# A change to a kernel

A Trainium2 kernel in raw Bass. Each change is traced through the code before it is run; then its result is given, and at the end why.

## The inputs

From the reference program:

~~~python
D_MODEL = 1024
BATCH = 1
SEQ = 256
DEPTH = 2
N_META = 16
BLOCK = 128
PAD = BLOCK - N_META
ROPE_THETA = 10000.0
NORM_EPS = 1e-6
MASK_VALUE = -1e30
MLA_HEADS = 8
MLA_Q_LORA = 256
MLA_KV_LORA = 128
MLA_NOPE = 64
MLA_ROPE = 32
MLA_V = 64
MLA_QK = MLA_NOPE + MLA_ROPE
SB_HEADS = 8
SB_HEAD_DIM = 64
DIFF_HEADS = 4
DIFF_HEAD_DIM = 64
DIFF_V_DIM = 2 * DIFF_HEAD_DIM
N_BRANCHES = 3
MLA_OUT = MLA_HEADS * MLA_V
SB_OUT = SB_HEADS * SB_HEAD_DIM
DIFF_QK = DIFF_HEADS * 2 * DIFF_HEAD_DIM
DIFF_OUT = DIFF_HEADS * DIFF_V_DIM
BRANCH_WIDTH = MLA_OUT + SB_OUT + DIFF_OUT
D_FF = 4 * D_MODEL
IN_SIZES = (MLA_Q_LORA, MLA_KV_LORA, MLA_ROPE,
            SB_OUT, SB_OUT, SB_OUT,
            DIFF_QK, DIFF_QK, DIFF_OUT,
            N_BRANCHES * D_MODEL)
IN_COLS = sum(IN_SIZES)
GRID_W = 64
CTX_LEN = 256
N_MIXERS = 4
MIX_RET, MIX_NAT, MIX_POOL, MIX_SWA = 0, 1, 2, 3
N_RET = len(range(MIX_RET, DEPTH, N_MIXERS))
N_NAT = len(range(MIX_NAT, DEPTH, N_MIXERS))
def setup_inputs(seed=0):
    out = dict(first_inputs(seed))
    for name, value in second_inputs(seed + 1).items():
        if name != "x":
            out[name + "_2"] = value
    return out
def setup_inputs(seed=0):
    import zlib
    import numpy as np
    out = dict(_drawn_inputs(seed))
    spreads = {}
    factors = {'ln1_g': 2.728,
     'mla_cq_norm_g': 8.0,
     'mla_ckv_norm_g': 8.0,
     'mla_q_norm_g': 8.0,
     'mla_k_norm_g': 8.0,
     'diff_q_norm_g': 5.307,
     'diff_k_norm_g': 5.942,
     'diff_lambda': 3.595,
     'diff_out_norm_g': 5.27,
     'gate_b': 8.0,
     'b_mod_2': 8.0,
     'norm_g_2': 8.0,
     'ret_gn_g_2': 8.0,
     'nat_rpb_2': 64.0,
     'final_norm_g_2': 8.575}
    for name, (base, spread) in spreads.items():
        noise = np.random.default_rng([zlib.crc32(name.encode()), seed]).standard_normal(out[name].shape)
        drawn = base * np.exp(spread * noise) if base else spread * noise
        out[name] = jnp.asarray(drawn.astype(out[name].dtype))
    for name, factor in factors.items():
        out[name] = (out[name] * factor).astype(out[name].dtype)
    return out
~~~

## The kernel

This version passes the check below. Parts that the changes do not touch are left out, as marked.

~~~python
from contextlib import ExitStack, contextmanager
import math
import numpy as np
import concourse.bass as bass
from concourse import mybir
F32 = mybir.dt.float32
F32R = mybir.dt.float32r
ACT = mybir.ActivationFunctionType
ALU = mybir.AluOpType
AX = mybir.AxisListType.X
P = 128
D = 1024
NC = D // P
NX, NM, NCTX = 256, 16, 256
T1 = NX + NM
T2 = NX + NCTX
# ... lines 17 to 22 left out
RH, RQK, RV = 4, 256, 512
NH, GW = 16, 64
# ... lines 25 to 28 left out
RAW, AHEAD, BANKS = 4, 3, 4
# ... lines 30 to 42 left out
R_COS, R_SIN, R_A, R_B, R_F, R_G = 0, 256, 512, 1024, 1536, 2048
R_WIN = 2560
R_N = R_WIN + GW
PL = 52
(P_LN1, P_LN2, P_CQ, P_CKV, P_MQ, P_MK, P_DQ, P_DK, P_LAM, P_DO, P_GB) = (0, 8, 16, 18, 19, 20, 21, 22, 23, 27, 28)
P_C = DEPTH * PL
P_BMOD = P_C + 2 * NC
P_NG = P_BMOD + DEPTH * MODT
P_GN = P_NG + DEPTH * 3 * NC
P_DEC = P_GN + RH * RV // P
P_FG = P_DEC + 2 * RH
P_N = P_FG + NC
# ... lines 55 to 61 stand in the diff
UNIT_FILLS, SPREAD_FILL = len(UNIT_FILL) + 1, (4, 9, 14, 19)
assert UNIT_FILLS + len(SPREAD_FILL) == 16
UNIT_LAG = 2
BRANCH_ORDER = ((0, 0), (0, 1), (1, 0), (0, 2), (1, 1), (1, 2)) + tuple((mp, br) for mp in (2, 3) for br in range(3))
DIFF_LEAD, DIFF_FILL = 2, (1, 2, 1, 1)
GATE_ORDER = tuple(range(2 * NC, 3 * NC)) + tuple(range(2 * NC))
def up_tile(i):
    return i + sum(f < i for f in UP_FILL)
def parts(n, cuts):
    at = (0,) + cuts + (n,)
    return [(a, b - a) for a, b in zip(at, at[1:])]
# ... lines 73 to 76 left out
class Count:
    def __init__(self):
        self.static, self.reg, self.per, self.entry = 0, None, 0, 0
    def add(self, n=1):
        self.static += n
# ... lines 82 to 84 left out
    def slot(self, n, ahead=0):
        assert self.reg is None or self.per % n == 0
        return (self.static + ahead) % n
    def round(self, n):
        s = self.static // n
        return s if self.reg is None or not self.per else self.reg * (self.per // n) + s
class Lane:
    def __init__(self, eng):
        self.eng = eng
        self.panel, self.split, self.tile = Count(), Count(), Count()
        self.seen = {}
    def count(self, sem):
        return self.seen.setdefault(sem.name, Count())
    def take(self, sem, n=1, lag=0):
        c = self.count(sem)
        c.add(n)
        if c.reg is not None or c.static > lag:
            self.eng.wait_ge(sem, c.value(lag))
    def settle(self, sem):
        c = self.count(sem)
        if c.reg is not None or c.static:
            self.eng.wait_ge(sem, c.value())
# ... lines 107 to 119 left out
def build_program(nc, t):
    ctx = ExitStack()
    with ctx:
# ... lines 123 to 129 left out
        def sem(name):
            return ctx.enter_context(nc.semaphore(name))
        h = sb("h", NC * T2)
        xhi_at = place[0]
        xhi, xlo = sb("xhi", NC * T2, F32R), sb("xlo", NC * T2, F32R)
# ... lines 135 to 139 left out
        sq = sb("sq", 2 * T2)
        tmp = sb("tmp", 2 * T2)
# ... lines 142 to 147 left out
        sm = sb("small", 64)
# ... lines 149 to 152 left out
        def ar(name, at, floats, dt=F32):
            assert at + floats <= AW, (name, at + floats)
            return nc.alloc_sbuf_tensor_at(name, [P, floats], dt, offset=arena0 + 4 * at)
# ... lines 156 to 172 left out
        macc = ar("macc", AW - 1024, 1024)
        assert o + 2624 <= AW - 1024
        gates = ar("gates", 0, 16 * T1)
        gates_h = nc.alloc_sbuf_tensor_at("gates_h", [P, 7 * T1], F32, offset=xhi_at + 4 * NC * T1)
        gates_l = nc.alloc_sbuf_tensor_at("gates_l", [P, T1], F32, offset=xhi_at + 4 * (NC * T2 + NC * T1))
        mrg = ar("mrg", 20 * T1, 4 * T1)
        mhi, mlo = ar("mhi", 26 * T1, 8 * T1, F32R), ar("mlo", 34 * T1, 8 * T1, F32R)
        assert 42 * T1 <= outs1
        fhi, flo = ar("fhi", 0, FF1 * T1, F32R), ar("flo", FF1 * T1, FF1 * T1, F32R)
        ghi, glo = ar("ghi", 0, FF2 * T2, F32R), ar("glo", FF2 * T2, FF2 * T2, F32R)
        qk2 = ar("qk2", 0, RH * 4 * T2)
        v2 = ar("v2", 8192, 4 * RH * RV)
# ... lines 185 to 190 stand in the diff
        vn = ar("vn", 6144, 4 * D)
        nhi, nlo = ar("nhi", 10240, 8 * NX, F32R), ar("nlo", 12288, 8 * NX, F32R)
        bia = ar("bia", 14336, 2 * 384)
        nsc = ar("nsc", 19072, 3 * 512)
        npt = ar("npt", 19072 + 3 * 512, 2 * 512)
        def gate_at(i):
            return (gates, i * T1) if i < 16 else (gates_h, (i - 16) * T1) if i < 23 else (gates_l, 0)
        ps = ctx.enter_context(nc.psum_tensor("ps", [P, 8 * 512], F32))
        def bank(b, lo=0, hi=512, p0=0, p1=P):
            return ps[p0:p1, b * 512 + lo:b * 512 + hi]
        landed = [sem(f"panel_landed{i}") for i in range(RAW)]
        mod_landed = [sem(f"mod_panel_landed{i}") for i in range(2)]
        bias_in = [sem(f"bias_landed{i}") for i in range(2)]
        bank_free = [sem(f"bank_evacuated{i}") for i in range(BANKS)]
        const_in, tables_in, small_in, up_in, ctx_in, rtab_in, out_in, bias_made = (
            sem(n) for n in ("constants_landed", "tables_landed", "x_landed", "mla_up_weights_landed", "context_landed", "retention_tables_landed", "output_stored", "bias_by_column_stored"))
        hi_split, lo_split, panel_done, tile_done, mod_done = (
            sem(n) for n in ("weights_hi_split", "weights_lo_split", "panel_products_done", "tile_inside_panel_done", "mod_panel_products_done"))
        eps_set, silu_c, mod2_ready, mod_step = (sem(n) for n in ("eps_set", "silu_c_ready", "gains_and_gates_ready", "modulation_steps"))
        acc_ready, sc_used, gate_ready = sem("squares_accumulated"), sem("attention_scores_masked"), sem("gates_ready")
        diag_ready, rs_spread = sem("inverse_rms_on_diagonals"), sem("inverse_rms_on_all_partitions")
        sq_ready, stat_done, root_done, rs_ready, nx_ready, nhi_ready, nlo_ready = (
            sem(n) for n in ("squares_ready", "square_sums_done", "roots_done", "inverse_rms_ready", "normed_ready", "normed_hi_ready", "normed_lo_ready"))
        part_d, part_hi, part_lo = (sem(n) for n in ("hidden_ready", "hidden_hi_ready", "hidden_lo_ready"))
        dstep, astep = sem("dve_step"), sem("act_step")
        low_sq, low_ps, low_rs, low_inv, low_b, low_out, up_done, kr_ready = (
            sem("low_rank_" + n) for n in ("squares", "square_sums", "roots", "inverse_roots", "roots_broadcast", "normed", "up_products", "rope_key_copied"))
        u_sq, u_x, u_ps, u_rot, u_rs, u_inv, u_b, u_out = (
            sem("head_norm_" + n) for n in ("squares", "gained", "products", "rotation_read", "roots", "inverse_roots", "broadcast", "done"))
        s_ready, sm_ready, e_ready, p_ready, pt_ready, ptc_ready, ptm_ready, o_ready, ohi_ready, olo_ready = (
            sem("attention_" + n) for n in ("scores", "row_maxima", "exps", "probs", "transposed", "transposed_copied", "meta_transposed_copied", "out", "out_hi", "out_lo"))
        z_ready, ln_ready, soft_ready, cum_ready, arg_ready, stick_ready = (
            sem("stick_" + n) for n in ("scores_copied", "log", "softplus", "suffix_sums", "exponent", "weights"))
        lam_prod, lam_ps, lam_e, do_sq, do_ps, do_rs, do_inv, do_b, do_out = (
            sem("diff_" + n) for n in ("lambda_products", "lambda_sums", "lambda_exps", "out_squares", "out_square_sums", "out_roots", "out_inverse_roots", "out_roots_broadcast", "out_normed"))
        dk_e, rope_ready, r_arg, r_e, r_s, r_p, r_o, r_mu, r_cen, r_sq, r_var, r_rs, r_gn = (
# ... lines 227 to 232 stand in the diff
        def width1(layer):
            return NX if layer == DEPTH - 1 else T1
        def wait_tiles(lane):
            for b in range(BANKS):
                k = (lane.tile.static - b + BANKS - 1) // BANKS
                if k > 0:
                    lane.eng.wait_ge(bank_free[b], k)
        def wait_tile(lane, n):
            lane.eng.wait_ge(bank_free[n % BANKS], n // BANKS + 1)
# ... lines 242 to 247 left out
        def _(sp):
# ... lines 249 to 251 left out
            for s in range(2):
                sp.dma_start(raw[:, s * PW:(s + 1) * PW], t["panels"][s, :, :]).then_inc(landed[s], 16)
            sp.dma_start(con[:, C_ROW:C_N], t["con"][:, C_ROW:C_N]).then_inc(tables_in, 16)
            for s in range(2, RAW):
                sp.dma_start(raw[:, s * PW:(s + 1) * PW], t["panels"][s, :, :]).then_inc(landed[s], 16)
            trips = n_panels // RAW - 1
            with sp.Fori(0, trips) as i:
                for s in range(RAW):
                    sp.wait_ge(panel_done, i * RAW + (s + 1))
                    sp.dma_start(raw[:, s * PW:(s + 1) * PW],
                                 t["panels"][bass.ds(i * RAW + (RAW + s), 1), :, :].rearrange("a p n -> p (a n)")).then_inc(landed[s], 16)
            for s in range(n_panels % RAW):
                sp.wait_ge(panel_done, trips * RAW + s + 1)
                sp.dma_start(raw[:, s * PW:(s + 1) * PW], t["panels"][(trips + 1) * RAW + s, :, :]).then_inc(landed[s], 16)
# ... lines 266 to 270 left out
        def _(pool):
# ... lines 272 to 275 left out
            def mod_group(g, last=False):
# ... lines 277 to 335 left out
        def _(pe):
            lane = Lane(pe)
            ones, ident = con[:, C_ONES:C_ONES + P], con[:, C_ID:C_ID + P]
            def three(out, w_hi, w_lo, x_hi, x_lo, start, stop):
                pe.matmul(out, w_hi, x_hi, start=start, stop=False)
                pe.matmul(out, w_hi, x_lo, start=False, stop=False)
                return pe.matmul(out, w_lo, x_hi, start=False, stop=stop)
            def panel():
                s = lane.panel.slot(RAW)
                lane.panel.add()
                pe.wait_ge(lo_split, lane.panel.value())
                return (lambda u, n=P: whi[:, s * PW + u * P:s * PW + u * P + n],
                        lambda u, n=P: wlo[:, s * PW + u * P:s * PW + u * P + n])
            def new_bank():
                b, r = lane.tile.slot(BANKS), lane.tile.round(BANKS)
                if not isinstance(r, int) or r > 0:
                    pe.wait_ge(bank_free[b], r)
                lane.tile.add()
                return b
            def mod_group():
                b = new_bank()
                lane.take(mod_step, MS)
                for j in range(4):
                    for s in range(2):
                        last = pe.matmul(bank(b, 2 * j + s, 2 * j + s + 1), macc[:, s * 512 + j * P:s * 512 + (j + 1) * P], ones[:, 0:1], start=True, stop=True)
                last.then_inc(mod_done, 1)
            def first_tiles(T, w):
# ... lines 363 to 365 left out
                for k, j in order:
                    if j == 0:
                        lane.take(nlo_ready)
                    wh, wl = pans[j]
# ... lines 370 to 372 left out
            def tiles(n, x_hi, x_lo, T, w, first=False, mod_at=(), mod_first=False):
                if mod_first:
                    mod_group()
                for i, (_, count) in enumerate(parts(n, mod_at)):
                    if i:
                        mod_group()
                    tiles_run(count, x_hi, x_lo, T, w, first and i == 0)
            def tiles_run(n, x_hi, x_lo, T, w, first):
# ... lines 381 to 383 left out
                def one():
                    b = new_bank()
                    wh, wl = panel()
# ... lines 387 to 400 left out
            def feature(T):
                b = new_bank()
                wh, wl = panel()
# ... lines 404 to 406 left out
            def token_quarter(banks, q, tok, w):
                wh, wl = panel()
                for kk in range(2):
                    k = 2 * q + kk
                    for b, (c0, n) in zip(banks, tok):
                        xh, xl = xhi[:, k * w + c0:k * w + c0 + n], xlo[:, k * w + c0:k * w + c0 + n]
                        out = bank(b, 0, 512, 0, n)
                        pe.matmul(out, xh, wh(4 * kk, 512), start=(k == 0), stop=False)
                        pe.matmul(out, xl, wh(4 * kk, 512), start=False, stop=False)
                        last = pe.matmul(out, xh, wl(4 * kk, 512), start=False, stop=(k == NC - 1))
                last.then_inc(panel_done, 1)
            def token_tiles(groups, tok, w):
                for _ in range(groups):
                    banks = [new_bank() for _ in tok]
                    for q in range(4):
                        token_quarter(banks, q, tok, w)
# ... lines 423 to 435 left out
            def residual_tiles(K, x_hi, x_lo, T, w, norm=None, mod_after=(), ready=None):
                norm = T if norm is None else norm
                u = 0
                for m in range(NC):
                    b = new_bank()
                    for k in range(K):
                        if m == 0 and ready is not None and k in (0, K - 2, K - 1):
                            lane.take(ready, 1 if k else K - 2)
                        if u == 0:
                            wh, wl = panel()
# ... lines 446 to 548 left out
            for layer in range(DEPTH):
# ... lines 550 to 652 left out
                def branch(mp, br):
                    wh, wl = panel()
# ... lines 655 to 659 left out
                    last.then_inc(panel_done, 1)
# ... lines 661 to 669 left out
                for mp, br in BRANCH_ORDER[2:]:
                    if (mp, br) == (0, 2):
                        lane.take(olo_ready, DH)
                    branch(mp, br)
                    if br == 2 and mp in MOD_BRANCH:
                        mod_group()
                residual_tiles(NC, mhi, mlo, T, T1, ready=part_lo)
                tiles(FF1, xhi, xlo, T, T1, first=True, mod_at=MOD_TILES, mod_first=True)
                residual_tiles(FF1, fhi, flo, T, T1, norm=T1 if layer < DEPTH - 1 else T2, mod_after=MOD_FF, ready=part_lo)
            def swiglu_pe(T, norm=None, mod=False, mod_after=()):
                tiles(2 * FF2, xhi, xlo, T, T2, first=True, mod_at=MOD_TILES2 if mod else ())
                residual_tiles(FF2, ghi, glo, T, T2, norm=norm, mod_after=mod_after, ready=part_lo)
# ... lines 682 to 690 stand in the diff
                            q = (r * 4 + kk) * T2
                            k = (r * 4 + 2 + kk) * T2
# ... lines 693 to 725 stand in the diff
                tiles(8, xhi, xlo, NX, T2, first=True)
                tiles(8, xhi, xlo, T2, T2)
                token_tiles(2, [(i * P, P) for i in range(4)], T2)
                wait_tiles(lane)
                def nat_scores(u):
                    hh, tt = divmod(u, 2)
                    p0, c = 64 * (hh % 2), hh // 2
                    if u >= 4:
                        pe.wait_ge(n_sc, u - 3)
                    pe.matmul(bank(u % 4), qn[p0:p0 + 64, c * NX + tt * P:c * NX + (tt + 1) * P], kn[p0:p0 + 64, c * T2:(c + 1) * T2], start=True, stop=True).then_inc(n_s, 1)
                def nat_values(u):
                    hh, tt = divmod(u, 2)
# ... lines 738 to 763 left out
        def _(act):
            lane = Lane(act)
            def split():
                if lane.split.reg is None and lane.split.static >= n_panels:
                    return
                s = lane.split.slot(RAW)
                act.wait_ge(landed[s], (lane.split.round(RAW) + 1) * 16)
                act.activation(whi[:, s * PW:(s + 1) * PW], raw[:, s * PW:(s + 1) * PW], ACT.Copy).then_inc(hi_split, 1)
                lane.split.add()
            def next_panel(before=None):
                lane.panel.add()
                act.wait_ge(panel_done, lane.panel.value())
                if before:
                    before()
                split()
            def panels(n, body=None, extra=(), tiles_each=1, first=0):
                trips, rest = divmod(n, 4)
                if trips:
                    with lane.loop(trips, [(lane.panel, 4), (lane.split, 4), (lane.tile, 4 * tiles_each)] + [(lane.count(s), 4 * k) for s, k in extra]) as i:
                        for j in range(4):
                            next_panel()
                            if body:
                                body(i * 4 + (first + j))
                            lane.tile.add(tiles_each)
                for j in range(rest):
                    next_panel()
                    if body:
                        body(first + trips * 4 + j)
                    lane.tile.add(tiles_each)
            def col(tens, i, w, n):
                return tens[:, i * w:i * w + n] if isinstance(i, int) else tens[:, bass.ds(i * w, n)]
# ... lines 795 to 844 left out
            for layer in range(DEPTH):
# ... lines 846 to 849 left out
                first = lane.tile.static
# ... lines 851 to 881 left out
                def filler(n):
# ... lines 883 to 888 left out
                    if n < 8:
                        b = lane.tile.slot(BANKS)
                        dst = (sbq, sbk)[n // 4]
# ... lines 892 to 1049 left out
                def squared(i, lag=2):
                    b = lane.tile.slot(BANKS)
                    act.wait_ge(bank_free[b], lane.tile.round(BANKS) + 1)
                    lane.take(part_lo, lag=lag)
                    act.activation(sq[:, (b % 2) * T2:(b % 2) * T2 + T], tmp[:, (b % 2) * T2:(b % 2) * T2 + T], ACT.Square).then_inc(part_d, 1)
# ... lines 1055 to 1076 left out
            def swiglu(layer, j, T, norm_=None, mod=False, mod_after=()):
                norm(T, shifts(layer, j, T), then=ACT.Silu)
                def pair(i):
                    next_panel()
                    b = lane.tile.slot(BANKS)
                    act.activation(tmp[:, (b // 2) * T2:(b // 2) * T2 + T], bank(b, 0, T), ACT.Silu).then_inc(bank_free[b], 1)
# ... lines 1083 to 1086 left out
                    act.activation(col(ghi, i, T2, T), sq[:, (b // 2) * T2:(b // 2) * T2 + T], ACT.Copy).then_inc(part_hi, 1)
# ... lines 1088 to 1093 left out
            def block2():
                lane.take(mod2_ready)
                swiglu(0, 0, T2, None, True, MOD_FF2)
                act.dma_start(rtab[:, :], t["rtab"]).then_inc(rtab_in, 16)
                norm(T2, shifts(0, 1, T2))
                act.activation(sm[:, 0:8], par[:, P_DEC:P_DEC + 2 * RH], ACT.Abs).then_inc(astep, 1)
                lane.take(astep)
                act.activation(sm[:, 8:16], sm[:, 0:8], ACT.Exp, scale=-1.0).then_inc(dk_e, 1)
                def qk_copy(i0):
                    def body(i):
                        b = lane.tile.slot(BANKS)
                        hd, c = divmod(i, 2)
                        act.activation(qk2[:, (hd * 4 + i0 + c) * T2:(hd * 4 + i0 + c + 1) * T2], bank(b), ACT.Copy, scale=1.0 if i0 == 0 else RQK ** -0.5).then_inc(bank_free[b], 1)
                    return body
                for i0 in (0, 2):
                    for i in range(8):
                        lane.tile.add(i0 * 4 + i in MOD_TILES_R)
# ... lines 1111 to 1116 stand in the diff
                    def evacuate():
# ... lines 1118 to 1133 stand in the diff
                    for c in range(4):
                        b = lane.tile.slot(BANKS)
                        lane.take(r_o)
                        act.activation(qk2[:, (r * 4 + c) * T2:(r * 4 + c + 1) * T2], bank(b), ACT.Copy).then_inc(bank_free[b], 1)
                        lane.tile.add()
                    for c in range(4):
# ... lines 1140 to 1159 stand in the diff
                swiglu(1, 0, T2, mod=True, mod_after=MOD_FF3)
                act.dma_start(rtab[:, :], t["rtab"]).then_inc(rtab_in, 16)
                norm(T2, shifts(1, 1, T2))
                def q_copy(i):
                    b = lane.tile.slot(BANKS)
                    act.activation(col(qn, i, NX, NX), bank(b, 0, NX), ACT.Copy, scale=64 ** -0.5).then_inc(bank_free[b], 1)
                panels(8, q_copy)
                def k_copy(i):
                    b = lane.tile.slot(BANKS)
                    act.activation(col(kn, i, T2, T2), bank(b), ACT.Copy).then_inc(bank_free[b], 1)
                panels(8, k_copy)
                for g in range(2):
                    for _ in range(3):
                        next_panel()
                    def evacuate():
                        for tt in range(4):
                            b = lane.tile.slot(BANKS)
                            if tt % 2 == 0:
                                act.activation(vn[:, tt * D + g * 512:tt * D + (g + 1) * 512], bank(b), ACT.Copy).then_inc(bank_free[b], 1)
                            lane.tile.add()
                    next_panel(evacuate)
                def nat_copy(u):
# ... lines 1182 to 1184 left out
                    act.activation(nsc[:, (u % 3) * 512 + 256:(u % 3) * 512 + 512], bank(u % 4, 256, 512), ACT.Copy).then_inc(n_cx, 1)
                def nat_exp(u):
# ... lines 1187 to 1189 left out
                    act.activation(v, v, ACT.Exp, bias=sm[:, a:a + 1], accum_out=sm[:, 3 + a:4 + a]).then_inc(n_e, 1)
                def nat_hi(hh):
                    p0, c = 64 * (hh % 2), hh // 2
                    act.wait_ge(n_o, 2 * hh + 2)
                    act.activation(nhi[p0:p0 + 64, c * NX:(c + 1) * NX], bank(6 + hh % 2, 0, 256, p0, p0 + 64), ACT.Copy).then_inc(n_hi, 1)
# ... lines 1195 to 1197 left out
                for u in range(2 * NH):
# ... lines 1199 to 1205 left out
                    act.activation(npt[:, (u % 2) * 512:(u % 2) * 512 + 512], bank(4 + u % 2), ACT.Copy).then_inc(n_pt, 1)
# ... lines 1207 to 1215 left out
        def _(dve):
# ... lines 1217 to 1220 left out
            def split():
                if lane.split.reg is None and lane.split.static >= n_panels:
                    return
                s = lane.split.slot(RAW)
                lane.split.add()
                dve.wait_ge(hi_split, lane.split.value())
                dve.tensor_tensor(wlo[:, s * PW:(s + 1) * PW], raw[:, s * PW:(s + 1) * PW], whi[:, s * PW:(s + 1) * PW].bitcast(F32), ALU.subtract).then_inc(lo_split, 1)
            def next_panel(before=None):
                lane.panel.add()
                dve.wait_ge(panel_done, lane.panel.value())
                if before:
                    before()
                split()
            def panels(n, body=None, extra=(), tiles_each=1, first=0, before=None):
                def one(i):
                    next_panel(before and (lambda: before(i)))
                    if body:
                        body(i)
                    lane.tile.add(tiles_each)
                trips, rest = divmod(n, 4)
                if trips:
                    with lane.loop(trips, [(lane.panel, 4), (lane.split, 4), (lane.tile, 4 * tiles_each)] + [(lane.count(s), 4 * k) for s, k in extra]) as i:
                        for j in range(4):
                            one(i * 4 + (first + j))
                for j in range(rest):
                    one(first + trips * 4 + j)
            def col(tens, i, w, n):
                return tens[:, i * w:i * w + n] if isinstance(i, int) else tens[:, bass.ds(i * w, n)]
            def own(b):
                dve.wait_ge(bank_free[b], lane.tile.round(BANKS) + 1)
# ... lines 1251 to 1337 left out
            def copy(dst, b, scale=None, p0=0, p1=P, n=T1):
                if scale is None:
                    dve.tensor_copy(dst, bank(b, 0, n, p0, p1)).then_inc(bank_free[b], 1)
                else:
                    dve.tensor_scalar(dst, bank(b, 0, n, p0, p1), scale, None, ALU.mult).then_inc(bank_free[b], 1)
# ... lines 1343 to 1352 left out
            for layer in range(DEPTH):
# ... lines 1354 to 1526 left out
                for hh in range(DH):
# ... lines 1528 to 1537 left out
                    for i, (c0, n, rows) in enumerate(TILES3):
                        v, w_ = att[0:rows, at + c0:at + c0 + n], att[0:rows, at + 432 + c0:at + 432 + c0 + n]
# ... lines 1540 to 1563 left out
                def branch(mp, br):
                    def products():
                        for j in range(2):
                            tens, at = gate_at(br * NC + 2 * mp + j)
                            b, gate = lane.tile.slot(BANKS, j), tens[:, at:at + T]
                            dst = gate if br else mrg[:, (mp % 2 * 2 + j) * T1:(mp % 2 * 2 + j) * T1 + T]
# ... lines 1570 to 1576 left out
                    if br:
                        for j in range(2):
                            tens, at = gate_at(br * NC + 2 * mp + j)
                            dst = mrg[:, (mp % 2 * 2 + j) * T1:(mp % 2 * 2 + j) * T1 + T]
# ... lines 1581 to 1601 left out
                def hidden_lo(i):
                    b = lane.tile.slot(BANKS, -1)
                    w_ = sq[:, (b % 2) * T2:(b % 2) * T2 + T]
# ... lines 1605 to 1618 left out
            def mod_at(layer, j, kind):
# ... lines 1620 to 1634 left out
            def swiglu(layer, j, T, norm_=None, mod=False, mod_after=()):
                norm(T, gains2(layer, j, T), T2, shifts(layer, j, T))
                def pair(i):
                    next_panel()
                    a = lane.tile.slot(BANKS)
                    v, w_ = tmp[:, (a // 2) * T2:(a // 2) * T2 + T], sq[:, (a // 2) * T2:(a // 2) * T2 + T]
# ... lines 1641 to 1643 left out
                    def gated():
                        lane.settle(part_lo)
                        dve.tensor_tensor(w_, v, bank(b, 0, T), ALU.mult).then_inc(bank_free[b], 1)
# ... lines 1647 to 1650 left out
                    dve.tensor_tensor(col(glo, i, T2, T), w_, col(ghi, i, T2, T).bitcast(F32), ALU.subtract).then_inc(part_lo, 1)
# ... lines 1652 to 1661 left out
            def block2():
                def modulations(layer, js):
                    for j in js:
# ... lines 1665 to 1667 left out
                        dst = gsc[:, 2 * at:2 * at + 2 * NC].rearrange("p (c s) -> p c s", s=2)
# ... lines 1669 to 1680 left out
                step(dve.reciprocal(sm[:, 16:24], sm[:, 16:24]))
                step(dve.tensor_tensor(sm[:, 8:16], sm[:, 8:16], sm[:, 16:24], ALU.mult))
                step(dve.tensor_tensor(sm[:, 16:24], sm[:, 8:16], sm[:, 8:16], ALU.mult))
                step(dve.memset(sm[:, 24:32], 1.0 / 17))
                for k in (15, 13, 11, 9, 7, 5, 3, 1):
                    step(dve.tensor_tensor(sm[:, 24:32], sm[:, 24:32], sm[:, 16:24], ALU.mult))
                    step(dve.tensor_scalar(sm[:, 24:32], sm[:, 24:32], 1.0 / k, None, ALU.add))
                step(dve.tensor_tensor(sm[:, 24:32], sm[:, 24:32], sm[:, 8:16], ALU.mult))
                step(dve.tensor_scalar(sm[:, 32:40], dc, 0.0, None, ALU.min))
                step(dve.scalar_tensor_tensor(sm[:, 32:40], sm[:, 24:32], -2.0, sm[:, 32:40], ALU.mult, ALU.add))
                for i in range(16):
                    if i in MOD_TILES_R:
                        mod_tiles()
# ... lines 1694 to 1712 stand in the diff
                    t1, t2_ = two(tmp[:, 0:512]), two(tmp[:, 512:1024])
                    dve.tensor_tensor(t1, x2, si, ALU.mult).then_inc(dstep, 1)
                    dve.tensor_tensor(t2_, x1, si, ALU.mult).then_inc(dstep, 1)
                    lane.take(dstep, 2)
                    dve.tensor_tensor(x1, x1, co, ALU.mult).then_inc(dstep, 1)
                    dve.tensor_tensor(x2, x2, co, ALU.mult).then_inc(dstep, 1)
# ... lines 1719 to 1729 stand in the diff
                    lane.take(r_s)
                    for i in range(3):
                        last = dve.tensor_tensor(prb[:, i * 512:(i + 1) * 512], bank(4 + i), dec[:, (i % 2) * 512:(i % 2) * 512 + 512], ALU.mult)
                    last.then_inc(r_p, 1)
# ... lines 1734 to 1740 stand in the diff
                    o_ = lambda c: qk2[:, (r * 4 + c) * T2:(r * 4 + c + 1) * T2]
                    for c in range(4):
# ... lines 1743 to 1748 stand in the diff
                    for c in range(4):
# ... lines 1750 to 1769 stand in the diff
                swiglu(0, 2, T2, mod=True, mod_after=MOD_FF2)
                modulations(1, (0, 1))
                swiglu(1, 0, T2, mod=True, mod_after=MOD_FF3)
                modulations(1, (2,))
                norm(T2, gains2(1, 1, T2), T2, shifts(1, 1, T2))
                panels(16)
                for g in range(2):
                    for _ in range(3):
                        next_panel()
                    def evacuate():
                        for tt in range(4):
                            b = lane.tile.slot(BANKS)
                            if tt % 2:
                                copy(vn[:, tt * D + g * 512:tt * D + (g + 1) * 512], b, None, 0, P, 512)
                            lane.tile.add()
                    next_panel(evacuate)
                def nat_masked(u):
                    hh, tt = divmod(u, 2)
# ... lines 1788 to 1798 left out
                    dve.tensor_reduce(sm[:, a:a + 1], nsc[:, a * 512:(a + 1) * 512], AX, ALU.max, negate=True).then_inc(n_mx, 1)
                dve.wait_ge(rtab_in, 32)
                nat_masked(0)
                nat_masked(1)
                for u in range(2 * NH):
# ... lines 1804 to 1807 left out
                    dve.tensor_scalar(v, v, sm[:, 6 + a:7 + a], None, ALU.mult).then_inc(n_p, 1)
                    if u + 2 < 2 * NH:
                        nat_masked(u + 2)
                    if u % 2 == 0 and u or u == 2 * NH - 1:
# ... lines 1812 to 1814 left out
                        dve.tensor_tensor(nlo[p0:p0 + 64, c * NX:(c + 1) * NX], bank(6 + hh % 2, 0, 256, p0, p0 + 64), nhi[p0:p0 + 64, c * NX:(c + 1) * NX].bitcast(F32), ALU.subtract).then_inc(n_lo, 1)
# ... lines 1816 to 1819 left out
                for m in range(NC):
                    x = h[:, m * T2:m * T2 + NX]
                    dve.scalar_tensor_tensor(x, x, par[:, P_FG + m:P_FG + m + 1], bank(5, 0, NX), ALU.mult, ALU.mult).then_inc(fin_ready, 1)
            block2()
    return nc
def constants():
# ... lines 1826 to 1876 left out
    col = np.arange(P) % GW
# ... lines 1878 to 1889 left out
def all_panels(a):
    out = []
    for l in range(DEPTH):
        w = a["w_in"][l]
        cut = np.cumsum([0, 256, 128, 32, 512, 512, 512, 512, 512, 512, 3 * D])
        cq, ckv, kr, sq_, sk_, sv_, dq_, dk_, dv_, gt = (w[:, cut[i]:cut[i + 1]] for i in range(10))
        rope = np.zeros((D, P), np.float32)
# ... lines 1897 to 1966 left out
~~~

## The check

Each version is built for the chip and then run in the instruction-level simulator with its race detector on. The run must end, and the outputs must be finite and agree with the reference within bounds. A version can fail by a data race, a semaphore race, a deadlock, NaN or inf, wrong values, a read of memory that it has not written, or a refusal by the build. The simulator fills memory that was never written with NaN and refuses most reads of bytes that still belong to an earlier tile. The race detector takes semaphore waits and drains, with what follows from them, as order. Queue order serves between TensorE's matmuls and transposes, except in the row-tile case below; on another engine it does not order a compute instruction's write after an earlier compute instruction's read, whatever the distance. It also counts as data races, when nothing orders them, two engines on one PSUM bank and 32-partition quadrant, reads included; two matmuls from different row tiles of one tiling mode into one bank and quadrant; and two Pool instructions in which different Q7 cores both read or both write the same 16 partitions, the cores being counted from each operand's start partition. A wait on an engine's compute instruction covers its earlier compute instructions. Most reads of SBUF or PSUM bytes last written under another tensor's name are refused, padding included.

## Change 1, to the kernel above

~~~diff
--- before.py
+++ after.py
@@ -55,7 +55,7 @@
 QT = ((0, 128), (128, 128), (256, 16))
 MOD_UNIT, MOD_STICK, MOD_BRANCH = (6,), (0, 6), (1,)
 MOD_FF, MOD_FF2, MOD_RET, MOD_FF3 = (1, 6), (1, 6), (1, 6), (1,)
-MOD_TILES, MOD_TILES2, MOD_TILES_R, MOD_TILES_G = (20,), (12, 24, 36), (8,), (8,)
+MOD_TILES, MOD_TILES2, MOD_TILES_R, MOD_CORE = (20,), (12, 24, 36), (8,), (1,)
 assert DEPTH * 9 + 3 * 3 + 1 + 1 + 2 * 2 + 2 + 1 == DEPTH * MODT // 4
 UP_FILL = (3, 7, 11, 15)
 UNIT_FILL = tuple(u for u in range(1, 22) if u % 2)
@@ -185,6 +185,7 @@
         rtab = ar("rtab", 16384, R_N)
         dec = ar("dec", 19072, 4 * 256)
         prb = ar("prb", 20096, 6 * 256)
+        gated = ar("gated", 20096 + 6 * 256, 512)
         rlo = ar("rlo", 0, 16 * T2, F32R)
         rhi = ar("rhi", 8192, 16 * T2, F32R)
         qn, kn = ar("qn", 0, 8 * NX), ar("kn", 2048, 8 * T2)
@@ -227,6 +228,7 @@
             sem("retention_" + n) for n in ("decay_exp", "rope", "decay_exponents", "decays", "scores", "decayed_scores", "out", "out_sums", "centred", "squares", "square_sums", "roots", "normed"))
         n_s, n_sc, n_cx, n_mx, n_e, n_p, n_t, n_pt, n_o, n_hi, n_lo = (
             sem("neighbour_" + n) for n in ("scores", "biased", "context_copied", "row_maxima", "exps", "probs", "transposed", "transposed_copied", "out", "out_hi", "out_lo"))
+        wide_free = sem("wide_tiles_evacuated")
         fin_ready = sem("output_chunk_ready")
         block = ctx.enter_context(nc.Block())
         n_panels = t["panels"].shape[0]
@@ -682,9 +684,11 @@
             def block2():
                 swiglu_pe(T2, mod=True, mod_after=MOD_FF2)
                 tiles(16, xhi, xlo, T2, T2, first=True, mod_at=MOD_TILES_R)
-                token_tiles(4, [(i * P, P) for i in range(4)], T2)
-                wait_tiles(lane)
-                lane.take(rope_ready, RH)
+                tok = [(i * P, P) for i in range(4)]
+                token_tiles(1, tok, T2)
+                for q in range(4):
+                    token_quarter((4, 5, 6, 7), q, tok, T2)
+                token_tiles(1, tok, T2)
                 def ret_scores(r):
                     for i, (kt, q0) in enumerate(((0, 0), (1, 0), (2, 0), (3, 0), (2, NX), (3, NX))):
                         for kk in range(2):
@@ -693,33 +697,46 @@
                             last = pe.matmul(bank(4 + i // 2, (i % 2) * 256, (i % 2) * 256 + 256), qk2[:, k + kt * P:k + (kt + 1) * P],
                                              qk2[:, q + q0:q + q0 + NX], start=(kk == 0), stop=(kk == 1))
                     last.then_inc(r_s, 1)
+                def gate_panel():
+                    b = new_bank()
+                    wh, wl = panel()
+                    for k in range(NC):
+                        last = three(bank(b), wh(k), wl(k), xhi[:, k * T2:(k + 1) * T2], xlo[:, k * T2:(k + 1) * T2], k == 0, k == NC - 1)
+                    last.then_inc(panel_done, 1)
+                lane.take(wide_free, 4)
+                lane.take(rope_ready)
                 ret_scores(0)
+                token_tiles(1, tok, T2)
+                wait_tiles(lane)
+                lane.take(rope_ready, RH - 1)
                 for r in range(RH):
                     lane.take(r_p)
                     for c in range(4):
                         b = new_bank()
-                        v = r * RV + c * P
+                        v = r * 2048 + c * P
                         for i in range(4):
-                            pe.matmul(bank(b, 0, 256), v2[:, i * 2048 + v:i * 2048 + v + P], prb[:, i * 256:(i + 1) * 256], start=(i == 0), stop=(i == 3))
+                            pe.matmul(bank(b, 0, 256), v2[:, v + i * 512:v + i * 512 + P], prb[:, i * 256:(i + 1) * 256], start=(i == 0), stop=(i == 3))
                         for i in (2, 3):
-                            last = pe.matmul(bank(b, 256, 512), v2[:, i * 2048 + v:i * 2048 + v + P], prb[:, (i + 2) * 256:(i + 3) * 256], start=(i == 2), stop=(i == 3))
+                            last = pe.matmul(bank(b, 256, 512), v2[:, v + i * 512:v + i * 512 + P], prb[:, (i + 2) * 256:(i + 3) * 256], start=(i == 2), stop=(i == 3))
                         last.then_inc(r_o, 1)
                     if r + 1 < RH:
                         ret_scores(r + 1)
-                    wait_tiles(lane)
                     if r:
                         pe.wait_ge(r_rs, r)
+                    wait_tiles(lane)
                     for c in range(4):
                         last = pe.matmul(bank(7), ones, qk2[:, (r * 4 + c) * T2:(r * 4 + c + 1) * T2], start=(c == 0), stop=(c == 3))
                     last.then_inc(r_mu, 1)
+                    gate_panel()
+                    lane.take(r_cen, 4)
                     for c in range(4):
                         lane.take(r_sq)
-                        if c == 0:
-                            lane.take(r_cen, 4)
                         last = pe.matmul(bank(7), ones, sq[:, (c % 2) * T2:(c % 2) * T2 + T2], start=(c == 0), stop=(c == 3))
                         last.then_inc(r_var, 1)
-                lane.take(r_gn, RH)
-                tiles(16, xhi, xlo, T2, T2, mod_at=MOD_TILES_G)
+                    for _ in range(3):
+                        gate_panel()
+                    if r in MOD_CORE:
+                        mod_group()
                 residual_tiles(16, rhi, rlo, T2, T2, mod_after=MOD_RET, ready=part_lo)
                 swiglu_pe(T2, mod=True, mod_after=MOD_FF2)
                 swiglu_pe(T2, mod=True, mod_after=MOD_FF3)
@@ -1111,6 +1128,11 @@
                         next_panel()
                         qk_copy(i0)(i)
                         lane.tile.add()
+                def decay(r):
+                    lane.take(r_arg)
+                    act.activation(dec[:, 0:512], dec[:, 0:512], ACT.Exp)
+                    act.activation(dec[:, 512:1024], rtab[:, R_F:R_F + 512], ACT.Exp, scale=sm[:, 32 + r:33 + r])
+                    act.activation(tmp[:, 0:512], rtab[:, R_G:R_G + 512], ACT.Exp, scale=sm[:, 36 + r:37 + r]).then_inc(r_e, 1)
                 for g in range(4):
                     for _ in range(3):
                         next_panel()
@@ -1118,16 +1140,24 @@
                         for tt in range(4):
                             b = lane.tile.slot(BANKS)
                             if tt % 2 == 0:
-                                act.activation(v2[:, tt * 2048 + g * 512:tt * 2048 + (g + 1) * 512], bank(b), ACT.Copy).then_inc(bank_free[b], 1)
-                            lane.tile.add()
+                                dst = v2[:, g * 2048 + tt * 512:g * 2048 + (tt + 1) * 512]
+                                if g == 1:
+                                    act.activation(dst, bank(4 + tt), ACT.Copy).then_inc(wide_free, 1)
+                                else:
+                                    act.activation(dst, bank(b), ACT.Copy).then_inc(bank_free[b], 1)
+                            lane.tile.add(g != 1)
                     next_panel(evacuate)
-                act.wait_ge(rtab_in, 16)
-                def decay(r):
-                    lane.take(r_arg)
-                    act.activation(dec[:, 0:512], dec[:, 0:512], ACT.Exp)
-                    act.activation(dec[:, 512:1024], rtab[:, R_F:R_F + 512], ACT.Exp, scale=sm[:, 32 + r:33 + r])
-                    act.activation(tmp[:, 0:512], rtab[:, R_G:R_G + 512], ACT.Exp, scale=sm[:, 36 + r:37 + r]).then_inc(r_e, 1)
-                decay(0)
+                    if g == 2:
+                        act.wait_ge(rtab_in, 16)
+                        decay(0)
+                def gate_in(i, func):
+                    next_panel()
+                    b = lane.tile.slot(BANKS)
+                    act.activation(v2[:, i * T2:(i + 1) * T2], bank(b), func).then_inc(bank_free[b], 1)
+                    lane.tile.add()
+                def gated_hi(i):
+                    lane.take(part_d)
+                    act.activation(rhi[:, i * T2:(i + 1) * T2], gated[:, :], ACT.Copy).then_inc(part_hi, 1)
                 for r in range(RH):
                     if r + 1 < RH:
                         decay(r + 1)
@@ -1140,20 +1170,20 @@
                         lane.take(r_cen)
                         lane.take(r_var, lag=2)
                         act.activation(sq[:, (c % 2) * T2:(c % 2) * T2 + T2], qk2[:, (r * 4 + c) * T2:(r * 4 + c + 1) * T2], ACT.Square).then_inc(r_sq, 1)
+                    gate_in(r * 4, ACT.Copy)
                     act.wait_ge(r_var, 4 * (r + 1))
                     act.activation(rs[:, :], bank(7), ACT.Sqrt, bias=eps[:, 0:1], scale=1.0 / RV).then_inc(r_rs, 1)
+                    act.preload_act_table(ACT.Silu)
+                    wait_tiles(lane)
+                    g0 = v2[:, r * 4 * T2:(r * 4 + 1) * T2]
+                    act.activation(g0, g0, ACT.Silu).then_inc(gate_ready, 1)
+                    for c in range(1, 4):
+                        gate_in(r * 4 + c, ACT.Silu)
+                        gated_hi(r * 4 + c - 1)
+                    gated_hi(r * 4 + 3)
+                    lane.tile.add(r in MOD_CORE)
                     if r + 2 < RH:
                         act.preload_act_table(ACT.Exp)
-                lane.take(r_gn, RH)
-                def silu_gate(i):
-                    b = lane.tile.slot(BANKS)
-                    act.activation(tmp[:, (b % 2) * T2:(b % 2) * T2 + T2], bank(b), ACT.Silu).then_inc(bank_free[b], 1)
-                    lane.take(part_d)
-                    act.activation(col(rhi, i, T2, T2), sq[:, (b % 2) * T2:(b % 2) * T2 + T2], ACT.Copy).then_inc(part_hi, 1)
-                act.preload_act_table(ACT.Silu)
-                for i, (at, n) in enumerate(parts(16, MOD_TILES_G)):
-                    lane.tile.add(i > 0)
-                    panels(n, silu_gate, extra=((part_d, 1),), first=at)
                 residual(16, T2, mod_after=MOD_RET)
                 swiglu(0, 2, T2, mod=True, mod_after=MOD_FF2)
                 lane.take(mod2_ready)
@@ -1694,19 +1724,8 @@
                     next_panel()
                     lane.tile.add()
                 dve.wait_ge(rtab_in, 16)
-                for g in range(4):
-                    for _ in range(3):
-                        next_panel()
-                    def evacuate():
-                        for tt in range(4):
-                            b = lane.tile.slot(BANKS)
-                            if tt % 2:
-                                copy(v2[:, tt * 2048 + g * 512:tt * 2048 + (g + 1) * 512], b, None, 0, P, 512)
-                            lane.tile.add()
-                    next_panel(evacuate)
-                    if g == 0:
-                        wait_tiles(lane)
-                    hd = qk2[:, g * 4 * T2:(g + 1) * 4 * T2].rearrange("p (a b n) -> p a b n", a=2, b=2)
+                def rope(hd):
+                    hd = qk2[:, hd * 4 * T2:(hd + 1) * 4 * T2].rearrange("p (a b n) -> p a b n", a=2, b=2)
                     x1, x2 = hd[:, :, 0, 0:NX], hd[:, :, 1, 0:NX]
                     co = rtab[:, R_COS:R_COS + NX].unsqueeze(1).broadcast_to([P, 2, NX])
                     si = rtab[:, R_SIN:R_SIN + NX].unsqueeze(1).broadcast_to([P, 2, NX])
@@ -1719,11 +1738,10 @@
                     lane.take(dstep, 2)
                     dve.tensor_tensor(x1, x1, t1, ALU.subtract)
                     dve.tensor_tensor(x2, x2, t2_, ALU.add).then_inc(rope_ready, 1)
-                lane.take(rope_ready, RH)
+                    lane.take(rope_ready)
                 def decay_args(r):
                     step(dve.tensor_scalar(dec[:, 0:512], rtab[:, R_B:R_B + 512], sm[:, 36 + r:37 + r], None, ALU.mult))
                     dve.scalar_tensor_tensor(dec[:, 0:512], rtab[:, R_A:R_A + 512], sm[:, 32 + r:33 + r], dec[:, 0:512], ALU.mult, ALU.add).then_inc(r_arg, 1)
-                decay_args(0)
                 def decayed(r):
                     lane.take(r_e)
                     step(dve.tensor_tensor(dec[:, 512:1024], dec[:, 512:1024], tmp[:, 0:512], ALU.add))
@@ -1734,7 +1752,33 @@
                     lane.take(r_p)
                     if r + 1 < RH:
                         decay_args(r + 1)
-                decayed(0)
+                for g in range(4):
+                    for q in range(3):
+                        next_panel()
+                        if g == 3 and q == 0:
+                            decayed(0)
+                    def evacuate():
+                        for tt in range(4):
+                            b = lane.tile.slot(BANKS)
+                            if tt % 2:
+                                dst = v2[:, g * 2048 + tt * 512:g * 2048 + (tt + 1) * 512]
+                                if g == 1:
+                                    dve.tensor_copy(dst, bank(4 + tt)).then_inc(wide_free, 1)
+                                else:
+                                    copy(dst, b, None, 0, P, 512)
+                            lane.tile.add(g != 1)
+                    next_panel(evacuate)
+                    if g == 0:
+                        wait_tiles(lane)
+                        rope(0)
+                        rope(1)
+                    elif g < 3:
+                        rope(g + 1)
+                    if g == 2:
+                        decay_args(0)
+                def ahead():
+                    lane.panel.add()
+                    split()
                 for r in range(RH):
                     lane.tile.add(4)
                     lane.take(r_mu)
@@ -1743,6 +1787,7 @@
                         dve.scalar_tensor_tensor(o_(c), bank(7), -1.0 / RV, o_(c), ALU.mult, ALU.add).then_inc(r_cen, 1)
                     if r + 1 < RH:
                         decayed(r + 1)
+                    ahead()
                     lane.take(r_rs)
                     lane.take(r_cen, 4)
                     step(dve.reciprocal(rs[:, :], rs[:, :]))
@@ -1750,20 +1795,24 @@
                         g = P_GN + r * 4 + c
                         last = dve.scalar_tensor_tensor(o_(c), o_(c), par[:, g:g + 1], rs[:, :], ALU.mult, ALU.mult)
                     last.then_inc(r_gn, 1)
-                lane.take(r_gn, RH)
-                def gated(i):
-                    b = lane.tile.slot(BANKS)
-                    v, w_ = tmp[:, (b % 2) * T2:(b % 2) * T2 + T2], sq[:, (b % 2) * T2:(b % 2) * T2 + T2]
-                    dve.wait_ge(bank_free[b], lane.tile.round(BANKS) + 1)
-                    lane.settle(part_lo)
-                    dve.tensor_tensor(w_, v, col(qk2, i, T2, T2), ALU.mult).then_inc(part_d, 1)
-                    lane.take(part_hi)
-                    dve.tensor_tensor(col(rlo, i, T2, T2), w_, col(rhi, i, T2, T2).bitcast(F32), ALU.subtract).then_inc(part_lo, 1)
-                    lane.count(part_lo).add()
-                for i, (at, n) in enumerate(parts(16, MOD_TILES_G)):
-                    if i:
+                    lane.take(r_gn)
+                    for c in range(4):
+                        i = r * 4 + c
+                        if c:
+                            b = lane.tile.slot(BANKS)
+                            own(b)
+                        else:
+                            lane.take(gate_ready)
+                        lane.tile.add()
+                        lane.settle(part_lo)
+                        dve.tensor_tensor(gated[:, :], v2[:, i * T2:(i + 1) * T2], o_(c), ALU.mult).then_inc(part_d, 1)
+                        if c < 3:
+                            ahead()
+                        lane.take(part_hi)
+                        dve.tensor_tensor(rlo[:, i * T2:(i + 1) * T2], gated[:, :], rhi[:, i * T2:(i + 1) * T2].bitcast(F32), ALU.subtract).then_inc(part_lo, 1)
+                        lane.count(part_lo).add()
+                    if r in MOD_CORE:
                         mod_tiles()
-                    panels(n, gated, extra=((part_hi, 1), (part_lo, 1)), first=at)
                 lane.settle(part_lo)
                 residual(16, T2, add2(0, 1), mod_after=MOD_RET)
                 wait_tiles(lane)
~~~

### Trace

1. The diff in order.
   - `MOD_TILES_G` becomes `MOD_CORE = (1,)`.
   - New tensor `gated`, 512 floats at arena 21632.
   - New semaphore `wide_free`.
   - PE: value group 1 goes to banks 4-7; `ret_scores(0)` runs before group 3; v2 is indexed by head; gate panels move into the retention loop.
   - ACT: `decay(0)` follows group 2; v2 evacuation is by head; `gate_in` and `gated_hi` replace `silu_gate`.
   - DVE: `rope` becomes a function; `decay_args(0)` and `decayed(0)` move earlier; `ahead()` and inline gating replace `gated(i)`.

2. Space. `prb` covers 20096..21632 and `gated` covers 21632..22144, with `npt` ending at 21632. `macc` starts at AW-1024, and AW is left out. `ghi`/`glo` coexist with mod groups, so 1024*FF2 lies below `macc`. FF2 is not printed, but `MOD_TILES2` reaches 36, and an FF2 of 22 would put `macc` at or above 22528. No printed line shows an overlap.

3. v2 layout. The writer uses `g * 2048 + tt * 512`, 512 wide, and the reader uses `r*2048 + c*128 + i*512`, 128 wide. For r=1, c=2, i=3 the read is 3840..3968, inside token tile 3 of head 1, columns 256..384. The layouts agree.

4. Wide banks. `token_quarter((4, 5, 6, 7), ...)` does not call `new_bank`. Could an earlier reader of banks 4-7 still run? The norm's consumers finish before `nlo_ready`, which the first q/k tile takes. ACT copies tt 0 and 2, and DVE copies tt 1 and 3, each after `panel_done` of the fourth quarter. That makes four increments, and PE takes all four before `ret_scores(0)` writes banks 4-6. The tile counters skip this group on ACT and DVE (`add(g != 1)`) and on PE, so rounds match.

5. Rope. After g=0, DVE runs `wait_tiles`, covering every q/k copy, then `rope(0)` and `rope(1)`; g=1 gives head 2 and g=2 gives head 3. PE takes 1, then `RH - 1` = 3. `ret_scores(0)` touches only qk2 0..2048, which is head 0. Reuse of tmp between ropes is closed by `lane.take(rope_ready)` at the end of each.

6. Decay. `decay(0)` writes `tmp[:, 0:512]`, which rope also uses. It waits for `r_arg`, issued after rope(3) has finished. `decayed(0)` runs at g=3, q=0 and needs `r_e` and `r_s`. ACT performs its last g=2 split before `decay(0)`, so DVE's split gets `hi_split`, and PE issues `ret_scores(0)` before group 3. No cycle exists. `decay(1)` waits for `r_arg` 2, issued after `take(r_p)`, so dec and tmp are no longer being read.

7. Retention trip r=0, order per engine.
   - PE: four out tiles, `ret_scores(1)`, `wait_tiles`, means in bank 7, gate panel 0, `r_cen` x4, variances, gate panels 1-3.
   - ACT: decay(1), four out copies, squares, `gate_in(0, Copy)`, Sqrt, Silu, then gate_in(1), gated_hi(0), gate_in(2), gated_hi(1), gate_in(3), gated_hi(2), gated_hi(3).
   - DVE: centre, decayed(1), `ahead`, normalise, then for each c gated, `ahead` (c<3), `part_hi`, rlo.

   The first `ahead` needs the `hi_split` of gate_in(0), which needs gate panel 0. PE issues that panel before waiting for the centring. The `ahead` at c=0 needs gate_in(1), which ACT issues before gated_hi(0). At c=2 it needs gate_in(3), before gated_hi(2). The order closes without deadlock.

8. `ahead` does not wait for `panel_done`. Could DVE overwrite wlo while PE reads it? Its split waits for `hi_split`, and ACT raises that only after waiting for the panel's `panel_done`. That wait closes the hazard transitively. Calls total 1+3 = 4 per head, equal to four gate panels and four ACT splits.

9. Tile counts. PE uses 4+1+3 tiles per head, plus one mod tile after r=1. ACT adds 4+4, plus `r in MOD_CORE`. DVE adds 4, then 4, then `mod_tiles()`, whose body is left out but already serves this role. At r=2, PE and ACT `wait_tiles` need the mod tile, which DVE frees at the end of r=1; that needs only r=1 work.

10. Overwrites. `gate_in` writes v2 chunk r*4+c, last read by the four value groups of head r; ACT took all four `r_o`. rhi chunk i lies on v2 chunk i, and ACT writes it after `part_d`, hence after DVE's read of the gate. rlo chunk i lies on qk2 chunk i. The ones matmuls and ACT squares finished before `r_rs`, and the DVE product itself is covered by `take(part_hi)`, since ACT waited for `part_d`. The `gated` buffer is reused only after `settle(part_lo)`.

11. In-place Silu on ACT reads what ACT Copy wrote. `wait_tiles(lane)` waits for that copy's `bank_free`, which supplies the completion. DVE waits for `gate_ready` at c=0 and `own(b)` for c=1..3. Is DVE's count of `gate_ready` aligned with layer use? Those takes stand in lines left out, and nothing printed shows a mismatch.

12. Bank 7. Means at r≥1 wait for `r_rs` ≥ r, after the ACT Sqrt read. Variances wait for four `r_cen`. Scores in banks 4-6 for r+1 follow `take(r_p)`. All accesses are ordered.

13. Removed waits. PE's `lane.take(r_gn, RH)` is replaced at the residual by `part_lo` takes of 14+1+1 = 16, each later than its `r_gn`. ACT's next use of sq follows `r_var` 16, and its use of tmp follows `r_cen`, issued after decayed(3) at r=2. PE, ACT and DVE each still handle 16 gate panels and one mod group.

14. Table loads: Silu is preloaded after Sqrt, and Exp for r=0,1 before the next decay. The Trainium skill states that the back end puts a load before each activation needing one, so a switch would not change values.

15. Forecast: every traced dependency closes. The riskiest new access is DVE's read of the in-place Silu result, closed by `gate_ready` if the unseen earlier counts are kept through the lane. Next is `ahead`, closed by `hi_split`. A pass is expected, with the remaining doubt on that counter and the place of `macc`.

Verdict before the run: it passes the check (chance of passing: 77 in 100).

### Result

The version passed the check. It also gave the right result on a Trainium2 chip.

## Why change 1 passed

A near version deadlocked:

~~~text
DeadlockException: Deadlock detected!
simulate(): machine quiescent with 46 timeline(s) still parked — deadlock:
  core 0 I-12772: parked on SemWait { wait: SyncWait { sync_type: semaphore, id: 110, ant_name: Some("bank_evacuated2"), wait_mode: sem_ge_imm, wait_value: Some(111), wait_reg: None }, receive_overhead_ns: 29 }
  core 0 I-20916: parked on SemWait { wait: SyncWait { sync_type: semaphore, id: 193, ant_name: Some("retention_out"), wait_mode: sem_ge_imm, wait_value: Some(12), wait_reg: None }, receive_overhead_ns: 8 }
[cut]
~~~

From that version to this one:

~~~diff
--- before.py
+++ after.py
@@ -1167,7 +1167,4 @@
                         act.activation(qk2[:, (r * 4 + c) * T2:(r * 4 + c + 1) * T2], bank(b), ACT.Copy).then_inc(bank_free[b], 1)
                         lane.tile.add()
-                    if r:
-                        for c in range(4):
-                            gated_hi(r * 4 - 4 + c)
                     for c in range(4):
                         lane.take(r_cen)
@@ -1183,9 +1180,9 @@
                     for c in range(1, 4):
                         gate_in(r * 4 + c, ACT.Silu)
+                        gated_hi(r * 4 + c - 1)
+                    gated_hi(r * 4 + 3)
                     lane.tile.add(r in MOD_CORE)
                     if r + 2 < RH:
                         act.preload_act_table(ACT.Exp)
-                for c in range(4):
-                    gated_hi(RH * 4 - 4 + c)
                 residual(16, T2, mod_after=MOD_RET)
                 swiglu(0, 2, T2, mod=True, mod_after=MOD_FF2)
~~~

The weakest point is the mod tile after head 1. PE issues `mod_group()` when `r in MOD_CORE`, and DVE empties it with `mod_tiles()` only after that head's four `lane.take(part_hi)`. The next four tiles are head 2's outputs. With `BANKS` = 4, the fourth reuses the mod tile's bank, so `new_bank()` waits for DVE.

In this version ACT issues `gated_hi(r * 4 + c - 1)` and `gated_hi(r * 4 + 3)` inside head r. DVE can therefore finish head 1 and free the bank without any head 2 output.

The near version ran `gated_hi(r * 4 - 4 + c)` in the next head, after all four `r_o` takes. This closes a cycle: PE waits for the mod tile's bank, DVE waits for `part_hi`, and ACT waits for the fourth output of head 2, which PE has not issued.

The message fits. `retention_out` at 12 is 4 * 2 + 4, that fourth output, and `bank_evacuated2` at 111 is likely PE's wait before it. DVE's wait on `part_hi` is likely too, since it is not in the printed part. The rule comes from the code's own waits, and the message confirms that it deadlocks.

The trace in hindsight. Steps 7 and 9 decided it: step 7 lists `gated_hi` inside the head, and step 9 says that freeing the mod tile "needs only r=1 work". Step 9 looked at the `wait_tiles` calls; PE meets the need earlier, in `new_bank()` for head 2's fourth output, and the trace did not link it to `part_hi`.

Step 2 guessed `FF2` and the place of `macc`. Steps 4, 9 and 11 leaned on left-out lines: the norm, the body of `mod_tiles()`, and earlier `gate_ready` takes. The pass settles the two doubts of step 15 for this build: `gated` clears `macc` well enough, and the `gate_ready` counts agree. The chip result is separate evidence that the values are right there.

To carry over. When a consumer's work is moved into a later loop trip on one engine, check tiles allotted only on some trips: within `BANKS` further tiles the producer needs that bank back, and its release must not wait for the moved work if that work waits for the tile that reuses the bank.
